# Two-layer block mixing retention, windowed attention, pooling and a gated recurrence

A Trainium2 kernel in Tile, and a series of changes to it. Each change is traced through the code, then its result is given.

Each of two layers normalizes the tokens in three column chunks, projects them with weights and activations split into a rounded high part and a remainder, and mixes them in four branches, pooling, recurrence, retention and windowed attention. Every projection is three matmul products per 128-row block, gathered in PSUM by the Tensor engine in written order, while the Scalar, Vector and GpSimd engines evacuate, split and gate. The mixers are generators on a list, advanced by `pump` between the chunks of the projections so that their work fills gaps. Tiles come from tagged pools with fixed slot counts, such as 17 for `vp`, 10 for `wp`, 12 for `hp` and 3 for `pp`. Semaphores derived from each tile's earlier reads and writes order the engines and the DMAs.

## The inputs

The reference program's inputs, by name, type and shape:

~~~text
x_prompt: float32 [1, 1024, 1024]
x_sample: float32 [8, 4, 1024]
state_ret: float32 [2, 8, 4, 32, 64]
cache_swa_k: float32 [2, 8, 128, 2, 64]
cache_swa_v: float32 [2, 8, 128, 2, 64]
state_pool: float32 [2, 8, 15, 256]
state_hgrn: float32 [2, 8, 4, 64, 64]
w_in: float32 [2, 1024, 7680]
w_branch: float32 [2, 1280, 1024]
w_out: float32 [2, 1024, 1024]
g_pre: float32 [2, 1024]
g_post: float32 [2, 1024]
attn_sink: float32 [2, 8]
w_pool: float32 [2, 4, 64, 64]
pool_scale: float32 [2, 256]
g_hgrn: float32 [2, 256]
lower_bounds: float32 [2, 256]
~~~

## The kernel

This version passes the check below. Parts that the changes do not touch are left out, as marked.

~~~python
import math
from contextlib import ExitStack
import numpy as np
import concourse.bass as bass
import concourse.tile as tile
from concourse import mybir
F32 = mybir.dt.float32
F32R = mybir.dt.float32r
U8 = mybir.dt.uint8
AF = mybir.ActivationFunctionType
ALU = mybir.AluOpType
AX = mybir.AxisListType
DEPTH = 2
DM = 1024
SEQ = 1024
NB = 8
NS = 4
T = SEQ + NB * NS
KT = DM // 128
CH = [(0, 400), (400, 400), (800, 256)]
EPS = 1e-6
NEG = -1e30
RD, RA, RB = 1.0, 0.8, 0.85
T_QD, T_FD, T_ID, T_UC, T_ZC, T_QA, T_KA, T_VA, T_ZD, T_QB, T_KB, T_VB, T_ZA, T_ZB, T_G = (
    0, 2, 4, 6, 8, 10, 11, 12, 14, 16, 20, 21, 22, 24, 28)
CV = (4, 4, 4, 4, 0, 0, 0, 0)
NX, XM = 2, (1, 4)
BR_NK = {"A": 2, "B": 4, "C": 2, "D": 2}
BR_OFF = {"A": 0, "B": 2, "C": 6, "D": 8}
BR_IDX = {"A": 0, "B": 1, "C": 2, "D": 3}
def build(tc, nc, I, O):
    ctx = ExitStack()
    with ctx, tc.manual_schedule(engines={mybir.EngineType.PE}):
        _build(ctx, tc, nc, I, O)
def _build(ctx, tc, nc, I, O):
    cp = ctx.enter_context(tc.tile_pool(name="cp", bufs=1))
    vp = ctx.enter_context(tc.tile_pool(name="vp", bufs=17))
    np_ = ctx.enter_context(tc.tile_pool(name="np", bufs=5))
    wp = ctx.enter_context(tc.tile_pool(name="wp", bufs=10))
    hp = ctx.enter_context(tc.tile_pool(name="hp", bufs=12))
    wt = ctx.enter_context(tc.tile_pool(name="wt", bufs=2))
    sm = ctx.enter_context(tc.tile_pool(name="sm", bufs=14))
    pp = ctx.enter_context(tc.tile_pool(name="pp", bufs=3, space=bass.MemoryType.PSUM))
    pm = ctx.enter_context(tc.tile_pool(name="pm", bufs=5, space=bass.MemoryType.PSUM))
    dr = ctx.enter_context(tc.tile_pool(name="dr", bufs=1, space=bass.MemoryType.DRAM))
    def V(dt=F32, name="v"):
        return vp.tile([128, 2, T], dt, tag="v", name=name)
    def N(n=400, dt=F32, name="n"):
        return np_.tile([128, n], dt, tag="n", name=name)
    def W(shape=(128, 512), dt=F32, name="w"):
        return wp.tile(list(shape), dt, tag="w", name=name)
    def H(shape=(128, 256), dt=F32, name="h"):
        return hp.tile(list(shape), dt, tag="h", name=name)
    def S(n, name="s"):
        return sm.tile([128, n], F32, tag="s", name=name)
    def PP(shape, name="ps"):
        return pp.tile(list(shape), F32, tag="p", name=name)
    def PM(shape, name="pq"):
        return pm.tile(list(shape), F32, tag="m", name=name)
    mm = nc.tensor.matmul
    vec = nc.vector
    act = nc.scalar
    gp = nc.gpsimd
    dma = nc.sync.dma_start
    ident = cp.tile([128, 128], F32, name="ident")
    blk1 = cp.tile([128, 128], F32R, name="blk1")
    blk1f = blk1.bitcast(F32)
    one = cp.tile([128, 128], F32, name="one")
    eps = cp.tile([128, 1], F32, name="eps")
    lvm = cp.tile([128, 4, 64], U8, name="lvm")
    vec.memset(eps, EPS)
    vec.memset(one, 1.0)
    xv = [V(F32, "xv") for _ in range(4)]
    def load_x(c):
        c0, n = CH[c]
        for k in range(4):
            dma(xv[k][:, :, c0:c0 + n], I["x"][:, 2 * k:2 * k + 2, c0:c0 + n])
    load_x(2)
    def load_consts():
        dma(ident, I["ident"])
        lvf = W((128, 256), F32, "lvf")
        dma(lvf, I["lvm"].rearrange("p a b -> p (a b)"))
        vec.tensor_copy(lvm.rearrange("p a b -> p (a b)"), lvf)
        b0 = W((128, 128), F32, "b0")
        dma(b0, I["blk"])
        vec.tensor_copy(blk1, b0)
        dma(lbt, I["lower"])
        for p in range(2):
            mx = S(1, "lbm")
            vec.tensor_reduce(mx, lbt[:, p, :], axis=AX.X, op=ALU.max, negate=True)
            ex = S(DEPTH, "lbe")
            act.activation(ex, lbt[:, p, :], AF.Exp, bias=mx)
            su = S(1, "lbs")
            vec.tensor_reduce(su, ex, axis=AX.X, op=ALU.add)
            vec.reciprocal(su, su)
            vec.tensor_scalar(ex, ex, su, None, op0=ALU.mult)
            for l in range(1, DEPTH):
                vec.tensor_add(ex[:, l:l + 1], ex[:, l:l + 1], ex[:, l - 1:l])
            for l in range(DEPTH):
                vec.tensor_sub(lb[:, l, p:p + 1], ex[:, l:l + 1], ex[:, 0:1])
        vec.tensor_scalar(omlb, lb, -1.0, 1.0, op0=ALU.mult, op1=ALU.add)
        for t_, n_ in ((gpost, "gpost"), (psc, "psc"), (ghg, "ghg"), (sink, "sink"), (sinks, "sinks")):
            dma(t_, I[n_])
        dma(bm, I["bm"])
        yield
    lbt = cp.tile([128, 2, DEPTH], F32, name="lbt")
    lb = cp.tile([128, DEPTH, 2], F32, name="lb")
    omlb = cp.tile([128, DEPTH, 2], F32, name="omlb")
    gpre = cp.tile([128, DEPTH, KT], F32, name="gpre")
    gpost = cp.tile([128, DEPTH, KT], F32, name="gpost")
    psc = cp.tile([128, DEPTH, 2], F32, name="psc")
    ghg = cp.tile([128, DEPTH, 2], F32, name="ghg")
    sink = cp.tile([128, DEPTH, 8], F32, name="sink")
    sinks = cp.tile([128, DEPTH, 2], F32, name="sinks")
    dma(gpre, I["gpre"])
    bm = cp.tile([32, 8], F32, name="bm")
    xmid = dr.tile([128, KT, T], F32, name="xmid")
    oA = dr.tile([128, DEPTH, 2, T], F32, name="oA")
    wend = []
    weights = {}
    wseq, wpos, wnext = [], {}, [0]
    def plan_w(key, src, n):
        wpos[key] = len(wseq)
        wseq.append((key, src, n))
    def load_w(key, src, n):
        if n <= 512:
            raw, hi, lo = W((128, n), F32, "br"), W((128, n), F32R, "bh"), W((128, n), F32R, "bl")
        else:
            raw = wt.tile([128, n], F32, tag="r", name="wr", bufs=1)
            hi = wt.tile([128, n], F32R, tag="h", name="wh", bufs=2)
            lo = wt.tile([128, n], F32R, tag="l", name="wl", bufs=2)
        dma(raw, src)
        act.copy(hi, raw)
        vec.tensor_sub(lo, raw, hi.bitcast(F32))
        weights[key] = (hi.rearrange("p (k m) -> p k m", m=128), lo.rearrange("p (k m) -> p k m", m=128))
    def prefetch(n):
        while wnext[0] < min(n, wend[-1]):
            load_w(*wseq[wnext[0]])
            wnext[0] += 1
    def get_w(key):
        if key in wpos:
            prefetch(wpos[key] + 1)
        return weights.pop(key)
    def load_halves(hi, lo, src):
        for h in range(2):
            sl = slice(512 * h, 512 * h + 512)
            raw = W((128, 512), F32, "wor")
            dma(raw, src[:, sl])
            act.copy(hi[:, sl], raw)
            vec.tensor_sub(lo[:, sl], raw, hi[:, sl].bitcast(F32))
    def load_v(key, src):
        v = V(F32R, "wv").rearrange("p a b -> p (a b)")
        hi, lo = v[:, 0:1024], v[:, 1024:2048]
        load_halves(hi, lo, src)
        weights[key] = [x.rearrange("p (k m) -> p k m", m=128) for x in (hi, lo)]
    def mm3(ps, w, n, hi, lo, nk):
        whi, wlo = w
        for k in range(nk):
            mm(ps, whi[:, k, :], hi(k), start=(k == 0), stop=False)
            mm(ps, whi[:, k, :], lo(k), start=False, stop=False)
            mm(ps, wlo[:, k, :], hi(k), start=False, stop=(k == nk - 1))
    def split(dhi, dlo, src):
        act.copy(dhi, src)
        vec.tensor_sub(dlo, src, dhi.bitcast(F32))
    def rms_rstd(ssum, n):
        ps = PM((128, n), "msps")
        mm(ps, one, ssum, start=True, stop=True)
        act.activation(ssum, ps, AF.Sqrt, bias=eps, scale=1.0 / DM)
        vec.reciprocal(ssum, ssum)
    def norm_stats(n, xk, rs):
        ps = PM((128, n), "msps")
        for k in range(KT):
            sq = W((128, n), F32, "sq")
            act.activation(sq, xk(k), AF.Square)
            mm(ps, one, sq, start=(k == 0), stop=(k == KT - 1))
        yield
        act.activation(rs, ps, AF.Sqrt, bias=eps, scale=1.0 / DM)
        vec.reciprocal(rs, rs)
    def norm_apply(l, c, xk, rs, hT):
        c0, n = CH[c]
        for k in range(KT):
            xs = xk(k)
            (gp if k % 2 else vec).tensor_mul(xs, xs, rs)
            hi = hT[0][k // 2][:, k % 2, c0:c0 + n]
            lo = hT[1][k // 2][:, k % 2, c0:c0 + n]
            g = gpre[:, l, k:k + 1]
            act.activation(hi, xs, AF.Copy, scale=g)
            vec.scalar_tensor_tensor(lo, xs, g, hi.bitcast(F32), op0=ALU.mult, op1=ALU.subtract)
            if k % 2:
                yield
    def new_hT():
        return ([V(F32R, "hhi") for _ in range(4)], [V(F32R, "hlo") for _ in range(4)])
    def pack(n, count, dt, name):
        per = 2 * T // n
        out = []
        while count - len(out) >= per or (count - len(out)) * n > 512:
            t = V(dt, name).rearrange("p a b -> p (a b)")
            out += [t[:, i * n:(i + 1) * n] for i in range(min(per, count - len(out)))]
        while len(out) < count:
            out.append(W((128, n), dt, name))
        return out
    def kview(tiles, c0, n):
        return lambda k: tiles[k // 2][:, k % 2, c0:c0 + n]
    class Layer:
        pass
    def w_in_src(l, t):
        return I["w_in"][l, t]
    def w_br_src(l, i, m):
        o, k = BR_OFF[i], BR_NK[i]
        return I["w_br"][l, m][:, o * 128:(o + k) * 128]
    def swap_rope(raw, dst, tab, mask, n):
        sh = N(n, F32, "ropesh")
        vec.stream_shuffle(sh, raw, mask)
        gp.tensor_mul(sh, sh, tab[:, 1, :])
        vec.tensor_mul(dst, raw, tab[:, 0, :])
        vec.tensor_add(dst, dst, sh)
    MASK_A = [(i + 16) % 32 for i in range(32)]
    MASK_B = [8 + i for i in range(8)] + [i for i in range(8)] + list(range(16, 32))
    def head_norm(src, g):
        prev = None
        items = [(p, c0, n) for p in range(2) for c0, n in CH]
        for it in items + [None]:
            if prev is not None:
                (p, c0, n), sq, (qh, ql) = prev
                v = src[:, p, c0:c0 + n]
                ps = PM((128, n), "hn")
                mm(ps, blk1, qh, start=True, stop=False)
                mm(ps, blk1, ql, start=False, stop=True)
                act.activation(sq, ps, AF.Sqrt, bias=eps, scale=1.0 / 64)
                vec.reciprocal(sq, sq)
                if g is None:
                    vec.tensor_mul(v, v, sq)
                else:
                    vec.scalar_tensor_tensor(v, v, g[p], sq, op0=ALU.mult, op1=ALU.mult)
            if it is not None:
                p, c0, n = it
                sq = W((128, n), F32, "hsq")
                act.activation(sq, src[:, p, c0:c0 + n], AF.Square)
                qh, ql = W((128, n), F32R, "hqh"), W((128, n), F32R, "hql")
                act.copy(qh, sq)
                gp.tensor_sub(ql, sq, qh.bitcast(F32))
                prev = (it, sq, (qh, ql))
            yield
    def mix_D(l, Q, F, VT):
        SBD = H((128, 2, 128), F32, "SBD")
# ... lines 246 to 249 left out
        LV = (4, 8, 16, 32)
# ... lines 251 to 272 left out
        def delta_mm(prs, nb):
            out = []
            for prh, prl in prs:
                ps = PM((128, nb, 10), "dps")
                psf = ps.rearrange("p n s -> p (n s)")
                mm(psf, blk1, prh, start=True, stop=False)
                mm(psf, blk1, prl, start=False, stop=True)
                out.append(ps)
            return out
        def delta_out(pss, Vj, nb):
            v4 = Vj.rearrange("p a (n f) -> p a n f", f=4)
            tmp = H((128, 2, nb, 4), F32, "dtmp")
# ... lines 285 to 294 left out
            return tmp
        def double(P, Sx, h, n):
            Pv = P.rearrange("p a (n f) -> p (a n) f", f=2 * h)
            Sv = Sx.rearrange("p a (n f) -> p (a n) f", f=2 * h)
            nb = 2 * n // (2 * h)
            vec.tensor_mul(Sv[:, :, 0:h], Sv[:, :, 0:h], Pv[:, :, 2 * h - 1:2 * h].to_broadcast([128, nb, h]))
            vec.tensor_mul(Pv[:, :, h:2 * h], Pv[:, :, h:2 * h], Pv[:, :, h - 1:h].to_broadcast([128, nb, h]))
        class Chunk:
            pass
        def views(s0, n):
            return Q[:, :, s0:s0 + n], F[:, :, s0:s0 + n], VT[:, :, s0:s0 + n]
# ... lines 306 to 335 left out
        def scores(c):
            X = [PM((128, 4, 2, 64), f"X{i}") for i in range(2)]
            for li in range(4):
                for p in range(2):
                    for h2 in range(2):
                        sl = slice(64 * h2, 64 * h2 + 64)
                        mm(X[h2][:, li, p, :], c.Kl[li // 2][sl, li % 2, p, :], Ql[sl, li, p, :], start=True, stop=True)
            Y = [PM((128, 2, 64), f"Y{i}") for i in range(2)]
            for p in range(2):
                for h2 in range(2):
                    sl = slice(64 * h2, 64 * h2 + 64)
                    mm(Y[h2][0:64, p, :], c.L[sl, 1, p, :], c.L[sl, 0, p, :], start=True, stop=True)
            for h2 in range(2):
                act.copy(sc[0:64, :, h2, 64:128], Y[h2][0:64])
            for li, h in enumerate(LV):
                mk = lvm[:, li:li + 1, :].to_broadcast([128, 2, 64]).rearrange("p a (n f) -> p a n f", f=h)
                for h2 in range(2):
                    dst = sc[:, :, h2, :].rearrange("p a (n f) -> p a n f", f=2 * h)[:, :, :, h:2 * h]
                    vec.copy_predicated(dst, mk, X[h2][:, li].rearrange("p a (n f) -> p a n f", f=h))
            tp = PM((128, 2, 256), "tpD")
            for p in range(2):
                nc.tensor.transpose(tp[:, 0, p * 128:(p + 1) * 128], c.V[:, p, :], ident)
            for p in range(2):
                nc.tensor.transpose(tp[:, 1, p * 128:(p + 1) * 128], c.S[:, p, :], ident)
            c.vn = H((128, 256), F32, "vnD")
            c.kdn = H((128, 256), F32, "kdnD")
            act.copy(c.vn, tp[:, 0])
            act.copy(c.kdn, tp[:, 1])
# ... lines 364 to 415 left out
        K = H((128, 2, 32), F32, "Kd")
        P = H((128, 2, 32), F32, "Pd")
# ... lines 418 to 468 left out
    def mix_C(l, U, CX):
        inv = H((128, 2, 16), F32, "invc")
        iw = H((128, 2), F32, "invw")
        dma(inv, I["invc"])
        dma(iw, I["invw"])
        wb = H((128, 2, 128), F32, "wpool")
        gp.memset(wb, 0.0)
        for t in range(2):
            for g in range(2):
                dma(wb[64 * g:64 * g + 64, t, 64 * g:64 * g + 64], I["w_pool"][l, 2 * t + g])
        dma(O["pool_p"][l], U[:, :, SEQ - 15:SEQ])
        ext = H((128, 2, 8, 16), F32, "ext_h")
        dma(ext[:, :, :, 1:16], I["st_pool"][l])
        yield
        for t in range(2):
            X, Y = CX[:, 0, :], CX[:, 1, :]
            u = U[:, t, :]
            ex = H((128, 8, 20), F32, "ext")
            vec.memset(ex[:, :, 0:1], 0.0)
            vec.tensor_copy(ex[:, :, 1:16], ext[:, t, :, 1:16])
            vec.tensor_copy(ex[:, :, 16:20], u[:, SEQ:T].rearrange("p (b t) -> p b t", t=4))
            dma(O["pool_s"][l, :, t], ex[:, :, 5:20])
            xs, ys = H((128, 8, 20), F32, "xs"), H((128, 8, 20), F32, "ys")
            def dbl(dst, src, sh, sl):
                vec.tensor_add(dst[sl, sh:SEQ], src[sl, sh:SEQ], src[sl, 0:SEQ - sh])
                vec.tensor_copy(dst[sl, 0:sh], src[sl, 0:sh])
            def dbs(dst, src, sh, lo, sl):
                vec.tensor_add(dst[sl, :, lo:20], src[sl, :, lo:20], src[sl, :, lo - sh:20 - sh])
            a, lo_, hi_ = slice(0, 128), slice(0, 64), slice(64, 128)
            dbl(X, u, 1, a)
            dbs(xs, ex, 1, 1, a)
            if t == 0:
                dbl(Y, X, 2, hi_)
                dbs(ys, xs, 2, 3, hi_)
            else:
                dbl(Y, X, 2, a)
                dbs(ys, xs, 2, 3, a)
                yield
                dbl(X, Y, 4, a)
                dbs(xs, ys, 4, 7, a)
                dbl(Y, X, 8, hi_)
                dbs(ys, xs, 8, 15, hi_)
            yield
            for sl, src, srs in ((lo_, X, xs), (hi_, Y, ys)):
                i16 = W((128, 16), F32, "i16")
                vec.tensor_mul(i16[sl], src[sl, 0:16], inv[sl, t, :])
                vec.tensor_sub(X[sl, 0:16], i16[sl], u[sl, 0:16])
                vec.scalar_tensor_tensor(X[sl, 16:SEQ], src[sl, 16:SEQ], iw[sl, t:t + 1], u[sl, 16:SEQ],
                                         op0=ALU.mult, op1=ALU.subtract)
                vec.scalar_tensor_tensor(X[sl, SEQ:T].rearrange("p (b t) -> p b t", t=4), srs[sl, :, 16:20],
                                         iw[sl, t:t + 1], ex[sl, :, 16:20], op0=ALU.mult, op1=ALU.subtract)
            yield
            for c0, n in CH:
                ps = PM((128, n), "psC")
                mm(ps, wb[:, t, :], X[:, c0:c0 + n], start=True, stop=True)
                act.activation(u[:, c0:c0 + n], ps, AF.Copy, scale=psc[:, l, t:t + 1])
            yield
    def mix_A(l, QK, VT):
# ... lines 527 to 532 left out
        SBD = H((128, 256), F32, "SBDA")
# ... lines 534 to 538 left out
        def prep(j):
            c = Chunk()
            c.j, s0 = j, 128 * j
            c.V, c.q, c.k = VT[:, :, s0:s0 + 128], QK[:, 0, s0:s0 + 128], QK[:, 1, s0:s0 + 128]
            for h in range(4):
                sl = slice(32 * h, 32 * h + 32)
                gp.tensor_copy(qb[sl, h % 2, :], c.q[sl])
            c.qd = H((128, 128), F32, "qdA")
            gp.tensor_mul(c.qd, c.q, qk[:, 0, :])
            return c
        def scores(c):
            sps = [PM((128, 2, 128), "spsA") for _ in range(2)]
            for pr in range(2):
                rl = slice(64 * pr, 64 * pr + 64)
                mm(sps[pr].rearrange("p h t -> p (h t)"), c.k[rl], qb[rl].rearrange("p h t -> p (h t)"),
                   start=True, stop=True)
            tps = PM((128, 3, 128), "tpA")
            for p in range(2):
                nc.tensor.transpose(tps[:, p, :], c.V[:, p, :], ident)
            nc.tensor.transpose(tps[:, 2, :], c.k, ident)
            c.Pm = W((128, 4, 128), F32, "PmA")
            for pr in range(2):
                vec.tensor_mul(c.Pm[:, 2 * pr:2 * pr + 2], sps[pr], dm[:, 2 * pr:2 * pr + 2])
            c.vn = H((128, 256), F32, "vnA")
            act.copy(c.vn, tps[:, 0:2, :].rearrange("p a b -> p (a b)"))
            c.kdn = H((128, 128), F32, "kdnA")
            vec.tensor_mul(c.kdn, tps[:, 2, :], qk[:, 1, :])
# ... lines 566 to 624 left out
        vn = H((32, 256), F32, "vnAs")
        act.copy(vn, tps[:, 0:2, :].rearrange("p a b -> p (a b)"))
        kdn = H((32, 128), F32, "kdnAs")
        vec.tensor_mul(kdn, tps[:, 2, :], kds)
        vms = []
        for h in range(4):
            vm = W((32, 8, 64), F32, "vmA")
            vec.tensor_mul(vm, vn[:, 64 * h:64 * h + 64].unsqueeze(1).to_broadcast([32, 8, 64]),
                           bm.unsqueeze(2).to_broadcast([32, 8, 64]))
            vms.append(vm)
        yield
        opi = PM((128, 2, 32), "opiAs")
        for p in range(2):
            for h2 in range(2):
                h = 2 * p + h2
                mm(opi[64 * h2:64 * h2 + 64, p, :], vn[:, 64 * h:64 * h + 64], Pm[:, h, :], start=True, stop=True)
        act.copy(Vj, opi)
        ops = PM((64, 8, 4, 4), "opsAs")
        for b in range(NB):
            mm(ops[:, b], St[:, b, :], qd[:, :, 4 * b:4 * b + 4], start=True, stop=True)
        for h in range(4):
            v = Vj[64 * (h % 2):64 * (h % 2) + 64, h // 2, :].rearrange("p (b t) -> p b t", t=4)
            vec.tensor_add(v, v, ops[:, :, h, :])
        yield
        kvp = PM((128, 8, 64), "kvAs")
        for h in range(4):
            mm(kvp[32 * h:32 * h + 32].rearrange("p b e -> p (b e)"), kdn[:, 32 * h:32 * h + 32],
               vms[h].rearrange("p b e -> p (b e)"), start=True, stop=True)
        vec.scalar_tensor_tensor(St, St, cd[:, 1:2], kvp, op0=ALU.mult, op1=ALU.add)
        dma(O["ret_s"][l], St)
        yield
        yield from head_norm(VT, None)
        dma(oA[:, l], VT)
    def softmax(ps_list, S_list, mask, sk, rows, nk):
        ng = sum(s.shape[1] for s in S_list)
        mx = S(ng, "mx")
        o = 0
        for ps, s in zip(ps_list, S_list):
            g = s.shape[1]
            vec.tensor_tensor(s, ps, mask.unsqueeze(1).to_broadcast([128, g, nk]), op=ALU.add)
            vec.tensor_reduce(mx[:, o:o + g], s, axis=AX.X, op=ALU.max)
            o += g
        nm = S(ng, "nm")
        vec.tensor_tensor(mx, mx, sk, op=ALU.max)
        vec.tensor_scalar(nm, mx, -1.0, None, op0=ALU.mult)
        es = S(ng, "es")
        vec.tensor_add(es, sk, nm)
        act.activation(es, es, AF.Exp)
        den = S(ng, "den")
        o = 0
        for s in S_list:
            for g in range(s.shape[1]):
                act.activation(s[:, g, :], s[:, g, :], AF.Exp, bias=nm[:, o:o + 1], accum_out=den[:, o:o + 1])
                o += 1
        vec.tensor_add(den, den, es)
        vec.reciprocal(den, den)
        o = 0
        for s in S_list:
            for g in range(s.shape[1]):
                vec.tensor_scalar(s[:, g, :], s[:, g, :], den[:, o:o + 1], None, op0=ALU.mult)
                o += 1
    def mix_B(l, QB, KV):
        msk = H((128, 256), F32, "swam")
        dma(msk, I["swam"])
        dma(O["k_p"][l], KV[:, 0, SEQ - 128:SEQ])
        vts = H((128, 2, 32), F32, "vts")
# ... lines 691 to 693 left out
        def prep(t):
            u = Unit()
            u.j, u.kv = divmod(t, 2)
            s0 = 128 * u.j
            if u.kv == 0:
                tp = PM((128, 128), "vtpB")
                nc.tensor.transpose(tp, KV[:, 1, s0:s0 + 128], ident)
                act.copy(KV[:, 1, s0:s0 + 128], tp)
            u.k0, u.nk = (s0 - 128, 256) if u.j else (0, 128)
            a = slice(64 * u.kv, 64 * u.kv + 64)
            b = slice(64 - 64 * u.kv, 128 - 64 * u.kv)
            u.Q = []
            for pr in range(2):
                qs = H((128, 2, 128), F32R, "QS")
                src = QB[pr][a, :, s0:s0 + 128]
                act.copy(qs[a], src)
                vec.tensor_sub(qs[b], src, qs[a].bitcast(F32))
                u.Q.append(qs)
            kh, kl = H((128, u.nk), F32R, "KSh"), H((128, u.nk), F32R, "KSl")
            src = KV[a, 0, u.k0:u.k0 + u.nk]
            act.copy(kh[a], src)
            act.copy(kh[b], src)
            vec.tensor_sub(kl[a], src, kh[a].bitcast(F32))
            vec.tensor_sub(kl[b], src, kh[a].bitcast(F32))
            u.K = (kh, kl)
            return u
        def scores(u):
            u.S, pss = [], []
            for pr in range(2):
                ps = PM((128, 2, u.nk), "spsB")
                for g in range(2):
                    mm(ps[:, g, :], u.Q[pr][:, g, :], u.K[0], start=True, stop=False)
                    mm(ps[:, g, :], u.Q[pr][:, g, :], u.K[1], start=False, stop=True)
                pss.append(ps)
                u.S.append(W((128, 2, u.nk), F32, "SB"))
            softmax(pss, u.S, msk[:, 256 - u.nk:256], sink[:, l, 4 * u.kv:4 * u.kv + 4], 128, u.nk)
        def trans(u):
            u.PT = []
            for hf in range(u.nk // 128):
                tp = PM((128, 4, 128), "ptp")
                for g in range(4):
                    nc.tensor.transpose(tp[:, g, :], u.S[g // 2][:, g % 2, hf * 128:hf * 128 + 128], ident)
                PT = W((128, 512), F32, "PT")
                if hf:
                    act.copy(PT, tp.rearrange("p g q -> p (g q)"))
                else:
                    vec.tensor_copy(PT, tp.rearrange("p g q -> p (g q)"))
                u.PT.append(PT)
        def outs(us):
            u = us[0]
            s0 = 128 * u.j
            ops = PM((128, 4, 128), "opsB")
            for hf in range(u.nk // 128):
                for kv in range(2):
                    sl = slice(64 * kv, 64 * kv + 64)
                    mm(ops[sl].rearrange("p g q -> p (g q)"),
                       KV[:, 1, u.k0 + hf * 128:u.k0 + hf * 128 + 128][:, sl], us[kv].PT[hf],
                       start=(hf == 0), stop=(hf == u.nk // 128 - 1))
            act.copy(QB[0][:, :, s0:s0 + 128], ops[:, 0:2, :])
            vec.tensor_copy(QB[1][:, :, s0:s0 + 128], ops[:, 2:4, :])
        us = []
# ... lines 755 to 774 left out
        vns = H((32, 128), F32, "vns")
        act.copy(vns, tp)
        dma(O["v_sn"][l], vns)
        mks = H((128, 132), F32, "swas")
        dma(mks, I["swas"])
        bmb = H((128, 2, 8), F32, "bmB")
        dma(bmb, I["bmB"])
        qs = H((128, 4, 4, 8), F32, "qs")
        for pr in range(2):
            vec.tensor_copy(qs[:, :, 2 * pr:2 * pr + 2, :], QB[pr][:, :, SEQ:T].rearrange("p g (c t) -> p c g t", t=8))
        yield
        Ss = []
        for kv in range(2):
            sl = slice(64 * kv, 64 * kv + 64)
            ps = PM((128, 2, 132), "spsBs")
            for b in range(NB):
                r = 32 * (b % 4)
                mm(ps[r:r + 32, b // 4, :], qs[sl, b // 2].rearrange("p g t -> p (g t)"), Ks[sl, b, :],
                   start=True, stop=True)
            Sx = W((128, 2, 132), F32, "SBs")
            sk = sinks[:, l, kv:kv + 1].to_broadcast([128, 2])
            softmax([ps], [Sx], mks, sk, 128, 132)
            pn = H((128, 2, 8, 4), F32, "pn")
            vec.tensor_mul(pn, Sx[:, :, 128:132].unsqueeze(2).to_broadcast([128, 2, 8, 4]),
                           bmb.unsqueeze(3).to_broadcast([128, 2, 8, 4]))
            Ss.append((Sx, pn))
            yield
        yield
        PTs = []
        for Sx, pn in Ss:
            tc_ = PM((128, 2, 128), "ptcs")
            tn = PM((32, 2, 128), "ptns")
            for hf in range(2):
                nc.tensor.transpose(tc_[:, hf, :], Sx[:, hf, 0:128], ident)
                nc.tensor.transpose(tn[:, hf, :], pn[:, hf].rearrange("p b t -> p (b t)"), ident)
            PTc = H((128, 2, 128), F32, "PTc")
            PTn = H((32, 2, 128), F32, "PTn")
            act.copy(PTc, tc_)
            vec.tensor_copy(PTn, tn)
            PTs.append((PTc, PTn))
        yield
        osp = PM((128, 2, 128), "osB")
        for kv in range(2):
            sl = slice(64 * kv, 64 * kv + 64)
            PTc, PTn = PTs[kv]
            for hf in range(2):
                mm(osp[sl, hf, :], vns[:, sl], PTn[:, hf, :], start=True, stop=False)
                for r in range(4):
                    b = 4 * hf + r
                    mm(osp[sl, hf, 32 * r:32 * r + 32], Vs[:, b, sl], PTc[:, hf, 32 * r:32 * r + 32],
                       start=False, stop=(r == 3))
        ov = osp.rearrange("p f (a r g c t) -> p (f a) r g c t", a=2, r=2, g=4, c=2)
        for r2 in range(2):
            for g in range(4):
                dst = QB[g // 2][:, g % 2, SEQ:T].rearrange("p (x r t) -> p x r t", r=2, t=4)
                vec.tensor_copy(dst[:, :, r2, :], ov[:, :, r2, g, r2, :])
        yield
    def list_gen(*gs):
        for g in gs:
            yield from g
    side = []
    phase = [0.0]
    def step():
        while side:
            try:
                next(side[0])
                return
            except StopIteration:
                side.pop(0)
    def pump(rate=1.0):
        phase[0] += rate
        while phase[0] >= 1.0:
            step()
            phase[0] -= 1.0
    def drain(g=None):
        while side and (g is None or g in side):
            step()
    def unit(L, w, consume, c):
        c0, n = CH[c]
        ps = PP((128, n), "pj")
        mm3(ps, w, n, kview(L.hT[0], c0, n), kview(L.hT[1], c0, n), KT)
        consume(ps, c0, n)
    def proj(L, l, t, consume, rate=1):
        w = get_w(("in", l, t))
        prefetch(wpos["in", l, t] + 2)
        for c in range(3):
            unit(L, w, consume, c)
            pump(rate)
    def run(g, n=None):
        k = 0
        for _ in g:
            k += 1
            if k == n:
                return
    def proj_first(L, l, ts, consumes, order, gens):
        ws = [get_w(("in", l, t)) for t in ts]
        for c in order:
            run(gens[c])
            for i, (w, f) in enumerate(zip(ws, consumes)):
                unit(L, w, f, c)
                for g in gens.get((c, i), ()):
                    run(g, 1)
        prefetch(wpos["in", l, T_QD] + 1)
    def z_phase(L, l, i, tbase, o_of, Y, rate):
        nk = BR_NK[i]
        for t in range(nk):
            def cons(ps, c0, n, t=t):
                sg = N(n, F32, "zsg")
                yh, yl = [y[t // 2][:, t % 2, c0:c0 + n] for y in Y]
                if i == "A":
                    act.activation(sg, ps, AF.Tanh, scale=0.5)
                    vec.scalar_tensor_tensor(sg, sg, 1.0, ps, op0=ALU.add, op1=ALU.mult)
                    gp.tensor_mul(sg, sg, o_of(t, c0, n))
                    act.activation(yh, sg, AF.Copy, scale=0.25)
                    vec.scalar_tensor_tensor(yl, sg, 0.25, yh.bitcast(F32), op0=ALU.mult, op1=ALU.subtract)
                else:
                    act.activation(sg, ps, AF.Sigmoid)
                    vec.tensor_mul(sg, ps, sg)
                    gp.tensor_mul(sg, sg, o_of(t, c0, n))
                    split(yh, yl, sg)
            proj(L, l, tbase + t, cons, rate)
    def gates(L, l, i, Y, first, last, rate, hook=None):
        nk = BR_NK[i]
        for m in range(KT):
# ... lines 899 to 911 left out
            for c0, n in CH:
# ... lines 913 to 933 left out
                pump(rate)
    def newY(nk):
        h = max(1, nk // 2)
        return ([V(F32R, "yhi") for _ in range(h)], [V(F32R, "ylo") for _ in range(h)])
    def plan(l):
        tiles = lambda t, n: [plan_w(("in", l, t + i), w_in_src(l, t + i), 1024) for i in range(n)]
        def g(i):
            for m in range(KT):
                t = T_G + 8 * BR_IDX[i] + m
                if BR_NK[i] == 2:
                    plan_w(("in", l, t), I["w_g" + i][l, m], 1280)
                else:
                    tiles(t, 1)
                    plan_w(("br", l, i, m), I["w_brB"][l, m], 512)
# ... lines 948 to 961 left out
    XADD = ((0, 1) * 4, (0, 1) * 4, (0, 1) * 4)
    def post(l, c, outs, ssum, stats, xt):
# ... lines 964 to 968 left out
        for m in range(KT):
# ... lines 970 to 972 left out
            if not last:
                if m == 0:
                    act.activation(s2, outs[m], AF.Square)
                else:
                    sq = N(n, F32, "sq")
                    act.activation(sq, outs[m], AF.Square)
                    vec.tensor_add(s2, s2, sq)
            if m % 2:
                yield
# ... lines 982 to 984 left out
    def layer(l, hT, order, gens):
        L = Layer()
        L.hT = hT
        L.acc = []
        def c_qd(t):
            def f(ps, c0, n):
                sg = N(n, F32, "qsg")
                act.activation(sg, ps, AF.Sigmoid)
                vec.tensor_mul(Q[:, t, c0:c0 + n], ps, sg)
            return f
        def c_fd(t):
            def f(ps, c0, n):
                sg = N(n, F32, "fsg")
                act.activation(sg, ps, AF.Sigmoid)
                vec.tensor_scalar(F[:, t, c0:c0 + n], sg, omlb[:, l, t:t + 1], lb[:, l, t:t + 1],
                                  op0=ALU.mult, op1=ALU.add)
            return f
        def c_copy(dst):
            def f(ps, c0, n):
                act.copy(dst[:, c0:c0 + n], ps)
            return f
        def c_rope(dst, tab, mask, scale=None):
            def f(ps, c0, n):
                raw = N(n, F32, "roperaw")
                act.activation(raw, ps, AF.Copy, scale=1.0 if scale is None else scale)
                swap_rope(raw, dst[:, c0:c0 + n], tab[:, :, c0:c0 + n], mask, n)
            return f
        def load_oA(t, c0, n):
            o = N(n, F32, "oAl")
            dma(o, oA[:, l, t, c0:c0 + n])
            return o
        U, VD = V(F32, "U"), V(F32, "VD")
        proj_first(L, l, [T_UC, T_UC + 1, T_ID, T_ID + 1][:2 + NX],
                   [c_copy(x[:, t, :]) for x in (U, VD) for t in range(2)][:2 + NX], order, gens)
        CX = V(F32, "CX")
        gC = mix_C(l, U, CX)
        side.append(gC)
        Q, F = V(F32, "Q"), V(F32, "F")
        for t in range(2):
            proj(L, l, T_QD + t, c_qd(t))
        for t in range(2):
            proj(L, l, T_FD + t, c_fd(t))
        for t in range(NX, 2):
            proj(L, l, T_ID + t, c_copy(VD[:, t, :]))
        drain()
        side.append(mix_D(l, Q, F, VD))
        Y = newY(2)
        z_phase(L, l, "C", T_ZC, lambda t, c0, n: U[:, t, c0:c0 + n], Y, RD)
        gates(L, l, "C", Y, True, False, RD)
        tabA = V(F32, "tabA")
        dma(tabA, I["ropeA"])
        QK, VA = V(F32, "QK"), V(F32, "VA")
        proj(L, l, T_QA, c_rope(QK[:, 0, :], tabA, MASK_A))
        proj(L, l, T_KA, c_rope(QK[:, 1, :], tabA, MASK_A))
        for t in range(2):
            proj(L, l, T_VA + t, c_copy(VA[:, t, :]))
        drain()
        side.append(mix_A(l, QK, VA))
        Y = newY(2)
        z_phase(L, l, "D", T_ZD, lambda t, c0, n: VD[:, t, c0:c0 + n], Y, RA)
        gates(L, l, "D", Y, False, False, RA)
        drain()
        tabB = V(F32, "tabB")
        dma(tabB, I["ropeB"])
        QB, KV = [V(F32, "QB0"), V(F32, "QB1")], V(F32, "KV")
        for g in range(4):
            proj(L, l, T_QB + g, c_rope(QB[g // 2][:, g % 2, :], tabB, MASK_B, scale=0.125))
        proj(L, l, T_KB, c_rope(KV[:, 0, :], tabB, MASK_B))
        proj(L, l, T_VB, c_copy(KV[:, 1, :]))
        side.append(mix_B(l, QB, KV))
        Y = newY(2)
# ... lines 1056 to 1058 left out
        Y = newY(4)
# ... lines 1060 to 1062 left out
        def conv(c):
            c0, n = CH[c]
            parts = pack(n, 2 * KT, F32R, "mT")
            mT.append((parts[0::2], parts[1::2]))
            for m in range(KT):
                split(parts[2 * m], parts[2 * m + 1], L.acc[m // 2][:, m % 2, c0:c0 + n])
                yield
# ... lines 1070 to 1074 left out
        def app(c):
            yield from norm_apply(l + 1, c, lambda k: allouts[c][k], stats[c], nh)
# ... lines 1077 to 1080 left out
        for c, (c0, n) in enumerate(CH):
# ... lines 1082 to 1085 left out
            for m in range(KT):
# ... lines 1087 to 1099 left out
                else:
                    sq = N(n, F32, "osq")
                    act.activation(sq, ps, AF.Square)
                    vec.tensor_add(ssum, ssum, sq)
                outs.append(om)
                if c == 0:
                    run(conv12, CV[m])
                elif 0 < m < 6 or (m == 6 and c == 1):
                    run(posts[c - 1], 1)
                if c == 2 and m % 2 and not last:
                    run(apps[0], 1)
                if c == 2 and m in XM[:NX] and not last:
                    t = T_ID + XM.index(m)
                    load_v(("in", l + 1, t), w_in_src(l + 1, t))
            if c == 0 and not last:
                wend.append(len(wseq))
                prefetch(wpos["in", l + 1, T_UC] + 2)
            xsrc = I["x"] if l == 0 else xmid[:, :, :]
            xt = []
            while len(xt) < KT:
                k = len(xt)
                g = min(2 * T // n, KT - k)
                t = V(F32, "xt").rearrange("p a b -> p (a b)")[:, 0:g * n].rearrange("p (k n) -> p k n", n=n)
                dma(t, xsrc[:, k:k + g, c0:c0 + n])
                xt += [t[:, i, :] for i in range(g)]
            posts[c] = post(l, c, outs, ssum, stats, xt)
        if last:
            run(posts[1])
            run(posts[2])
            return None, None, None
        gens = {0: apps[0], 1: apps[1], 2: apps[2],
                (0, 0): [posts[1], posts[2]], (1, 0): [posts[2]] * 4, (1, NX): [posts[2]]}
        return nh, (0, 1, 2), gens
    for l in range(DEPTH):
        plan(l)
        if l == 0:
            wend.append(len(wseq))
    hT = new_hT()
    order = (2, 0, 1)
    xk = lambda c: (lambda k: xv[k // 2][:, k % 2, CH[c][0]:CH[c][0] + CH[c][1]])
    rs = {c: W((128, CH[c][1]), F32, "rs") for c in order}
    st = {c: norm_stats(CH[c][1], xk(c), rs[c]) for c in order}
    gens = {c: norm_apply(0, c, xk(c), rs[c], hT) for c in order}
    run(st[2])
    prefetch(1)
    load_x(0)
    run(st[0], 1)
    run(gens[2])
    prefetch(2)
    run(st[0])
    load_x(1)
    for t in range(NX):
        load_v(("in", 0, T_ID + t), w_in_src(0, T_ID + t))
    gens[2, 1] = [st[1]] * 2
    gens[1, 1] = [load_consts()]
    for l in range(DEPTH):
        hT, order, gens = layer(l, hT, order, gens)
    drain()
def _constants():
    f = np.float32
    C = {}
    C["ident"] = np.eye(128, dtype=f)
    blk = np.kron(np.eye(2), np.ones((64, 64)))
    C["blk"] = blk.astype(f)
    pos = np.concatenate([np.arange(SEQ), np.tile(SEQ + np.arange(NS), NB)]).astype(f)
    def rope_tab(theta, half, d_of):
        inv = np.power(f(theta), -np.arange(half, dtype=f) / f(half)).astype(f)
        tab = np.zeros((128, 2, T), f)
        for p in range(128):
            d = d_of(p)
            if d < 2 * half:
                ang = (pos * inv[d % half]).astype(f).astype(np.float64)
                tab[p, 0] = np.cos(ang)
                tab[p, 1] = np.sin(ang) * (-1.0 if d < half else 1.0)
            else:
                tab[p, 0] = 1.0
        return tab
    C["ropeA"] = rope_tab(10000.0, 16, lambda p: p % 32)
    C["ropeB"] = rope_tab(500000.0, 8, lambda p: p % 64)
    lg = np.log1p(-np.power(2.0, -5.0 - np.arange(4))).astype(np.float64)
    sc = 32.0 ** -0.5
# ... lines 1181 to 1228 left out
def prepare(inp):
    g = {k: np.asarray(v) for k, v in inp.items()}
    A = dict(_constants())
# ... lines 1232 to 1262 left out
OUTS = {
# ... lines 1264 to 1292 left out
def kernel(**inputs):
    import concourse.bacc as _bacc
    from concourse.bass_utils import run_bass_kernel_spmd as _run
    nc = _bacc.Bacc("TRN2", target_bir_lowering=False, num_devices=1)
    arrays = prepare(inputs)
    I = {k: nc.dram_tensor("in_" + k, v.shape, mybir.dt.from_np(v.dtype), kind="ExternalInput").ap()
         for k, v in arrays.items()}
    O = {k: nc.dram_tensor("out_" + k, s, F32, kind="ExternalOutput").ap() for k, s in OUTS.items()}
    with tile.TileContext(nc) as tc:
        build(tc, nc, I, O)
    r = _run(nc, [{"in_" + k: v for k, v in arrays.items()}], core_ids=[0])
    return finish({k: np.asarray(r.results[0]["out_" + k]) for k in OUTS})
~~~

## The check

Each version is built for the chip and then run in the instruction-level simulator with its race detector on. The run must end, and the outputs must be finite and agree with the reference within bounds. A version can fail by a data race (a PSUM bank conflict among them), a semaphore race, a deadlock, NaN or inf, wrong values, a read of memory that it has not written, or a refusal by the build. The simulator fills memory that was never written with NaN and refuses most reads of bytes that still belong to an earlier tile. Tile gives a tile its slot at its first write; tiles of one tag take their slots in the order in which the code first writes them, while other ready work may be reordered; a deadlock over slots is found when the kernel is built.

## Change 1, to the kernel above

~~~diff
--- before.py
+++ after.py
@@ -102,6 +102,8 @@
         for t_, n_ in ((gpost, "gpost"), (psc, "psc"), (ghg, "ghg"), (sink, "sink"), (sinks, "sinks")):
             dma(t_, I[n_])
         dma(bm, I["bm"])
+        vec.tensor_scalar(nsink, sink, -1.0, None, op0=ALU.mult)
+        vec.tensor_scalar(nsinks, sinks, -1.0, None, op0=ALU.mult)
         yield
     lbt = cp.tile([128, 2, DEPTH], F32, name="lbt")
     lb = cp.tile([128, DEPTH, 2], F32, name="lb")
@@ -112,6 +114,8 @@
     ghg = cp.tile([128, DEPTH, 2], F32, name="ghg")
     sink = cp.tile([128, DEPTH, 8], F32, name="sink")
     sinks = cp.tile([128, DEPTH, 2], F32, name="sinks")
+    nsink = cp.tile([128, DEPTH, 8], F32, name="nsink")
+    nsinks = cp.tile([128, DEPTH, 2], F32, name="nsinks")
     dma(gpre, I["gpre"])
     bm = cp.tile([32, 8], F32, name="bm")
     xmid = dr.tile([128, KT, T], F32, name="xmid")
@@ -655,18 +659,16 @@
         yield
         yield from head_norm(VT, None)
         dma(oA[:, l], VT)
-    def softmax(ps_list, S_list, mask, sk, rows, nk):
+    def softmax(ps_list, S_list, mask, sk, nsk, nk):
         ng = sum(s.shape[1] for s in S_list)
-        mx = S(ng, "mx")
+        nm = S(ng, "nm")
         o = 0
         for ps, s in zip(ps_list, S_list):
             g = s.shape[1]
-            vec.tensor_tensor(s, ps, mask.unsqueeze(1).to_broadcast([128, g, nk]), op=ALU.add)
-            vec.tensor_reduce(mx[:, o:o + g], s, axis=AX.X, op=ALU.max)
-            o += g
-        nm = S(ng, "nm")
-        vec.tensor_tensor(mx, mx, sk, op=ALU.max)
-        vec.tensor_scalar(nm, mx, -1.0, None, op0=ALU.mult)
+            for i in range(g):
+                vec.tensor_tensor_reduce(s[:, i, :], ps[:, i, :], mask, -1.0, nsk(o), op0=ALU.add, op1=ALU.min,
+                                         accum_out=nm[:, o:o + 1])
+                o += 1
         es = S(ng, "es")
         vec.tensor_add(es, sk, nm)
         act.activation(es, es, AF.Exp)
@@ -674,7 +676,7 @@
         o = 0
         for s in S_list:
             for g in range(s.shape[1]):
-                act.activation(s[:, g, :], s[:, g, :], AF.Exp, bias=nm[:, o:o + 1], accum_out=den[:, o:o + 1])
+                act.activation(s[:, g, :], s[:, g, :], AF.Exp, bias=nm[:, o:o + 1], scale=-1.0, accum_out=den[:, o:o + 1])
                 o += 1
         vec.tensor_add(den, den, es)
         vec.reciprocal(den, den)
@@ -712,9 +714,9 @@
             kh, kl = H((128, u.nk), F32R, "KSh"), H((128, u.nk), F32R, "KSl")
             src = KV[a, 0, u.k0:u.k0 + u.nk]
             act.copy(kh[a], src)
-            act.copy(kh[b], src)
             vec.tensor_sub(kl[a], src, kh[a].bitcast(F32))
-            vec.tensor_sub(kl[b], src, kh[a].bitcast(F32))
+            dma(kh[b].bitcast(F32), kh[a].bitcast(F32))
+            dma(kl[b].bitcast(F32), kl[a].bitcast(F32))
             u.K = (kh, kl)
             return u
         def scores(u):
@@ -726,7 +728,8 @@
                     mm(ps[:, g, :], u.Q[pr][:, g, :], u.K[1], start=False, stop=True)
                 pss.append(ps)
                 u.S.append(W((128, 2, u.nk), F32, "SB"))
-            softmax(pss, u.S, msk[:, 256 - u.nk:256], sink[:, l, 4 * u.kv:4 * u.kv + 4], 128, u.nk)
+            softmax(pss, u.S, msk[:, 256 - u.nk:256], sink[:, l, 4 * u.kv:4 * u.kv + 4],
+                    lambda o: nsink[:, l, 4 * u.kv + o:4 * u.kv + o + 1], u.nk)
         def trans(u):
             u.PT = []
             for hf in range(u.nk // 128):
@@ -793,7 +796,7 @@
                    start=True, stop=True)
             Sx = W((128, 2, 132), F32, "SBs")
             sk = sinks[:, l, kv:kv + 1].to_broadcast([128, 2])
-            softmax([ps], [Sx], mks, sk, 128, 132)
+            softmax([ps], [Sx], mks, sk, lambda o: nsinks[:, l, kv:kv + 1], 132)
             pn = H((128, 2, 8, 4), F32, "pn")
             vec.tensor_mul(pn, Sx[:, :, 128:132].unsqueeze(2).to_broadcast([128, 2, 8, 4]),
                            bmb.unsqueeze(3).to_broadcast([128, 2, 8, 4]))
~~~

The change fuses `softmax`'s mask add and maximum into `tensor_tensor_reduce` with negated sinks, scales Exp by -1.0, and fills `kh[b]` and `kl[b]` by DMA. Two things are to be checked: whether `s` and `nm` leave the reduce with signs that make Exp yield score minus maximum, and whether `kh[b]` and `kl[b]` hold the same values as `kh[a]` and `kl[a]` when `scores` reads them.

The reduce adds `ps` and `mask` (`op0=ALU.add`), multiplies by `-1.0` into `s`, and folds `s` with `op1=ALU.min` from `nsk(o)` into `nm[:, o:o + 1]`. So `s` is minus the masked score, and `nm` is the least of minus sink and minus scores, which is minus the maximum. Exp with `scale=-1.0` then sees score minus maximum, at most 0; a key masked with `NEG = -1e30` gives 0. `es` adds `sk` and `nm`, sink minus maximum, on the same base. `load_consts` fills `nsink` and `nsinks` after the DMAs of the sinks.

`kh[a]` comes from `act.copy(kh[a], src)` and `kl[a]` from `vec.tensor_sub(kl[a], src, kh[a].bitcast(F32))`, 64 partitions each. Each `dma` has `bitcast(F32)` on both sides, so it moves already rounded bits unchanged to the other 64 partitions. The replaced lines computed the same two values from `src`. The DMAs wait for those writers, and the matmuls on `u.K[0]` and `u.K[1]` read all 128 partitions, so they wait for the DMAs' completion.

Verdict: it passes the check.

Result: the version passed the check.

## Change 2, on top of change 1

~~~diff
--- before.py
+++ after.py
@@ -676,7 +676,7 @@
         o = 0
         for s in S_list:
             for g in range(s.shape[1]):
-                act.activation(s[:, g, :], s[:, g, :], AF.Exp, bias=nm[:, o:o + 1], scale=-1.0, accum_out=den[:, o:o + 1])
+                act.activation(s[:, g, :], s[:, g, :], AF.Exp, bias=nm[:, o:o + 1], accum_out=den[:, o:o + 1])
                 o += 1
         vec.tensor_add(den, den, es)
         vec.reciprocal(den, den)
@@ -709,7 +709,7 @@
                 qs = H((128, 2, 128), F32R, "QS")
                 src = QB[pr][a, :, s0:s0 + 128]
                 act.copy(qs[a], src)
-                vec.tensor_sub(qs[b], src, qs[a].bitcast(F32))
+                gp.tensor_sub(qs[b], src, qs[a].bitcast(F32))
                 u.Q.append(qs)
             kh, kl = H((128, u.nk), F32R, "KSh"), H((128, u.nk), F32R, "KSl")
             src = KV[a, 0, u.k0:u.k0 + u.nk]
~~~

The change drops `scale=-1.0` from the Exp activation in `softmax` and moves the subtraction that fills `qs[b]` from `vec` to `gp`. Two things are to be checked: whether `gp.tensor_sub` may read partitions `a` and write partitions `b` with the right result, and whether the sign of `s` left by `tensor_tensor_reduce` suits an unscaled Exp with bias `nm`.

`src` is `QB[pr][a, :, s0:s0 + 128]` and `qs` an `hp` tile, both SBUF, which GpSimd can reach. With `u.kv` = 0 both inputs lie on partitions 0 to 63 and `qs[b]` on 64 to 127, 64 of each. The Trainium skill, "SBUF — State Buffer", says a compute engine, GpSimd included, takes each operand's partitions from dim 0 of that operand's own pattern. The shifted output is therefore legal and holds the same remainder.

In the version it starts from, `vec.tensor_tensor_reduce` multiplies the sum of `ps` and `mask` by `-1.0`, so `s` holds minus the masked score. `nm` is the minimum of those and of minus the sink, hence minus the maximum. Without the scale the exponent is `s` plus `nm`: minus score minus maximum.

A key masked with `NEG = -1e30` stands in `s` as +1e30. Adding `nm` leaves about 1e30, far beyond the 88.7 at which fp32 Exp overflows, so the activation writes infinity for every forbidden key.

Verdict: it produces NaN or inf.

Result: the version produced NaN or inf.

~~~text
NonfiniteError: dt.float32@SB_6227_set:[[256, 128], [1, 128]]_acted has 8128 nonfinite elements, 49.609375%
~~~

## Change 3, to the kernel above

~~~diff
--- before.py
+++ after.py
@@ -674,7 +674,7 @@
         o = 0
         for s in S_list:
             for g in range(s.shape[1]):
-                act.activation(s[:, g, :], s[:, g, :], AF.Exp, bias=nm[:, o:o + 1], accum_out=den[:, o:o + 1])
+                act.activation(s[:, g, :], s[:, g, :], AF.Exp, bias=nm[:, o:o + 1], scale=-1.0, accum_out=den[:, o:o + 1])
                 o += 1
         vec.tensor_add(den, den, es)
         vec.reciprocal(den, den)
~~~

The change adds `scale=-1.0` to the Exp activation that turns the scores in `softmax` into weights and sums them into `den`. Two things are to be checked: whether the sign of `s` at that point makes the scaled Exp with bias `nm` equal the exponential of score minus maximum, and whether the sums in `den` are on the same footing as `es` when the two are added.

Three lines fix the signs. The mask add writes score plus mask into `s` unnegated; `vec.tensor_tensor(mx, mx, sk, op=ALU.max)` completes the maximum; `vec.tensor_scalar(nm, mx, -1.0, None, op0=ALU.mult)` negates it. The old exponent, `s` plus `nm`, was score minus maximum and never above 0. With `scale=-1.0` it is minus score minus maximum. For a key masked with `NEG = -1e30` the product is +1e30, and `nm` does not change that magnitude. Exp in fp32 overflows past about 88.7, so the activation's output in `s` is infinite at each forbidden key.

`es` is built by `vec.tensor_add(es, sk, nm)` and an unscaled Exp, giving the exponential of sink minus maximum, at most 1. `den` takes the scaled activation's `accum_out`, a row sum that includes the infinities. The two are on different footings: `vec.tensor_add(den, den, es)` keeps infinity, its reciprocal is 0, and 0 times infinity is NaN. The Exp output in `s` is nonfinite before that add.

Verdict: it produces NaN or inf.

Result: the version produced NaN or inf.

~~~text
NonfiniteError: dt.float32@SB_6223_set:[[256, 128], [1, 128]]_acted has 8128 nonfinite elements, 49.609375%
~~~

## Change 4, to the kernel above

~~~diff
--- before.py
+++ after.py
@@ -68,8 +68,11 @@
     one = cp.tile([128, 128], F32, name="one")
     eps = cp.tile([128, 1], F32, name="eps")
     lvm = cp.tile([128, 4, 64], U8, name="lvm")
+    gpre = cp.tile([128, DEPTH, KT], F32, name="gpre")
+    dma(gpre, I["gpre"])
     vec.memset(eps, EPS)
     vec.memset(one, 1.0)
+    act.activation(S(1, "warm"), eps, AF.Sqrt)
     xv = [V(F32, "xv") for _ in range(4)]
     def load_x(c):
         c0, n = CH[c]
@@ -106,13 +109,11 @@
     lbt = cp.tile([128, 2, DEPTH], F32, name="lbt")
     lb = cp.tile([128, DEPTH, 2], F32, name="lb")
     omlb = cp.tile([128, DEPTH, 2], F32, name="omlb")
-    gpre = cp.tile([128, DEPTH, KT], F32, name="gpre")
     gpost = cp.tile([128, DEPTH, KT], F32, name="gpost")
     psc = cp.tile([128, DEPTH, 2], F32, name="psc")
     ghg = cp.tile([128, DEPTH, 2], F32, name="ghg")
     sink = cp.tile([128, DEPTH, 8], F32, name="sink")
     sinks = cp.tile([128, DEPTH, 2], F32, name="sinks")
-    dma(gpre, I["gpre"])
     bm = cp.tile([32, 8], F32, name="bm")
     xmid = dr.tile([128, KT, T], F32, name="xmid")
     oA = dr.tile([128, DEPTH, 2, T], F32, name="oA")
@@ -167,14 +168,32 @@
         mm(ps, one, ssum, start=True, stop=True)
         act.activation(ssum, ps, AF.Sqrt, bias=eps, scale=1.0 / DM)
         vec.reciprocal(ssum, ssum)
+    def raw_apply(c, xk, hT):
+        c0, n = CH[c]
+        for k in range(KT):
+            hi = hT[0][k // 2][:, k % 2, c0:c0 + n]
+            lo = hT[1][k // 2][:, k % 2, c0:c0 + n]
+            g = gpre[:, 0, k:k + 1]
+            act.activation(hi, xk(k), AF.Copy, scale=g)
+            vec.scalar_tensor_tensor(lo, xk(k), g, hi.bitcast(F32), op0=ALU.mult, op1=ALU.subtract)
     def norm_stats(n, xk, rs):
+        per = 2 * T // n
+        v = V(F32, "sqv").rearrange("p a b -> p (a b)")
+        sqs = [v[:, i * n:(i + 1) * n] for i in range(min(per, KT))]
+        sqs += [W((128, n), F32, "sq") for _ in range(KT - len(sqs))]
+        for k in range(KT):
+            act.activation(sqs[k], xk(k), AF.Square)
+        yield
         ps = PM((128, n), "msps")
         for k in range(KT):
-            sq = W((128, n), F32, "sq")
-            act.activation(sq, xk(k), AF.Square)
-            mm(ps, one, sq, start=(k == 0), stop=(k == KT - 1))
-        yield
-        act.activation(rs, ps, AF.Sqrt, bias=eps, scale=1.0 / DM)
+            q = slice(32 * (k % 4), 32 * (k % 4) + 32)
+            mm(ps[q], one[:, q], sqs[k], start=(k < 4), stop=(k >= 4))
+        part = N(n, F32, "mspart")
+        act.copy(part, ps)
+        yield
+        ps = PM((128, n), "mssum")
+        mm(ps, one, part, start=True, stop=True)
+        act.activation(rs, ps, AF.Sqrt, bias=eps, scale=1.0 / (32 * DM))
         vec.reciprocal(rs, rs)
     def norm_apply(l, c, xk, rs, hT):
         c0, n = CH[c]
@@ -849,10 +868,12 @@
     def drain(g=None):
         while side and (g is None or g in side):
             step()
-    def unit(L, w, consume, c):
+    def unit(L, w, consume, c, later=False):
         c0, n = CH[c]
         ps = PP((128, n), "pj")
         mm3(ps, w, n, kview(L.hT[0], c0, n), kview(L.hT[1], c0, n), KT)
+        if later:
+            return lambda: consume(ps, c0, n)
         consume(ps, c0, n)
     def proj(L, l, t, consume, rate=1):
         w = get_w(("in", l, t))
@@ -1014,8 +1035,11 @@
             dma(o, oA[:, l, t, c0:c0 + n])
             return o
         U, VD = V(F32, "U"), V(F32, "VD")
-        proj_first(L, l, [T_UC, T_UC + 1, T_ID, T_ID + 1][:2 + NX],
-                   [c_copy(x[:, t, :]) for x in (U, VD) for t in range(2)][:2 + NX], order, gens)
+        if l == 0:
+            first0(L, U, VD)
+        else:
+            proj_first(L, l, [T_UC, T_UC + 1, T_ID, T_ID + 1][:2 + NX],
+                       [c_copy(x[:, t, :]) for x in (U, VD) for t in range(2)][:2 + NX], order, gens)
         CX = V(F32, "CX")
         gC = mix_C(l, U, CX)
         side.append(gC)
@@ -1135,23 +1159,61 @@
         if l == 0:
             wend.append(len(wseq))
     hT = new_hT()
-    order = (2, 0, 1)
+    order = gens = None
     xk = lambda c: (lambda k: xv[k // 2][:, k % 2, CH[c][0]:CH[c][0] + CH[c][1]])
-    rs = {c: W((128, CH[c][1]), F32, "rs") for c in order}
-    st = {c: norm_stats(CH[c][1], xk(c), rs[c]) for c in order}
-    gens = {c: norm_apply(0, c, xk(c), rs[c], hT) for c in order}
-    run(st[2])
-    prefetch(1)
-    load_x(0)
-    run(st[0], 1)
-    run(gens[2])
-    prefetch(2)
-    run(st[0])
-    load_x(1)
-    for t in range(NX):
-        load_v(("in", 0, T_ID + t), w_in_src(0, T_ID + t))
-    gens[2, 1] = [st[1]] * 2
-    gens[1, 1] = [load_consts()]
+    rs = {c: W((128, CH[c][1]), F32, "rs") for c in (2, 0, 1)}
+    st = {c: norm_stats(CH[c][1], xk(c), rs[c]) for c in (2, 0, 1)}
+    na = {c: norm_apply(0, c, xk(c), rs[c], hT) for c in (2, 0, 1)}
+    def first0(L, U, VD):
+        raw_apply(2, xk(2), hT)
+        prefetch(1)
+        run(st[2], 1)
+        for t in range(NX):
+            load_v(("in", 0, T_ID + t), w_in_src(0, T_ID + t))
+        prefetch(2)
+        load_x(0)
+        load_x(1)
+        ws = [get_w(("in", 0, t)) for t in (T_UC, T_ID, T_ID + 1, T_UC + 1)]
+        dst = (U[:, 0, :], VD[:, 0, :], VD[:, 1, :], U[:, 1, :])
+        def scaled(i, c):
+            def f(ps, c0, n):
+                vec.tensor_mul(dst[i][:, c0:c0 + n], ps, rs[c])
+            return f
+        def plain(i):
+            def f(ps, c0, n):
+                act.copy(dst[i][:, c0:c0 + n], ps)
+            return f
+        u0 = unit(L, ws[0], scaled(0, 2), 2, later=True)
+        run(st[2], 1)
+        u1 = unit(L, ws[1], scaled(1, 2), 2, later=True)
+        run(st[2])
+        u0()
+        u1()
+        raw_apply(0, xk(0), hT)
+        unit(L, ws[2], scaled(2, 2), 2)
+        run(st[0], 1)
+        unit(L, ws[3], scaled(3, 2), 2)
+        run(st[0], 1)
+        u0 = unit(L, ws[0], scaled(0, 0), 0, later=True)
+        run(st[0])
+        u0()
+        run(st[1], 2)
+        unit(L, ws[1], scaled(1, 0), 0)
+        run(st[1])
+        run(na[1], 2)
+        unit(L, ws[2], scaled(2, 0), 0)
+        run(na[1])
+        unit(L, ws[3], scaled(3, 0), 0)
+        run(na[0], 2)
+        unit(L, ws[0], plain(0), 1)
+        run(na[0])
+        unit(L, ws[1], plain(1), 1)
+        run(load_consts())
+        run(na[2], 2)
+        unit(L, ws[2], plain(2), 1)
+        run(na[2])
+        unit(L, ws[3], plain(3), 1)
+        prefetch(wpos["in", 0, T_QD] + 1)
     for l in range(DEPTH):
         hT, order, gens = layer(l, hT, order, gens)
     drain()
~~~

The change starts layer 0 with `first0`, which projects unnormalized chunks 2 and 0 and scales the results by `rs`, and sums squares by quadrant in `norm_stats`. Two things are to be checked: whether every unit on those chunks reads raw `hT` and a finished `rs[c]` before `norm_apply` rewrites `hT`, and whether the four accumulation groups sharing `ps` stay independent and total 32 times the sum.

`raw_apply` writes chunk 2 of `hT` before its four units and chunk 0 before its own four. `norm_stats` writes `rs` only after its second yield. `u0()` and `u1()` follow the third call, `run(st[2])`, and the other two chunk 2 units come later still. For chunk 0, `u0()` follows the last `run(st[0])`, and three units follow that. `run(na[0], 2)` stands after `unit(L, ws[3], scaled(3, 0), 0)`, and `run(na[2], 2)` later yet, so `norm_apply` rewrites neither chunk early. `rs` is one factor per column, so it commutes with the projection. At most two deferred `ps` tiles hold two of the three `pp` slots.

Quadrant `k % 4` of `ps` gets two matmuls: `k` below 4 starts, `k` plus 4 accumulates. A row of `ps` is at most 1600 bytes, inside one bank. The Trainium skill, "PSUM — Partial Sum Buffer", limits a start's clearing to the bank and the quadrants written, so the groups are independent. Each quadrant holds its partial sum on 32 rows; `mm(ps, one, part, start=True, stop=True)` totals 32 times the sum, and `scale=1.0 / (32 * DM)` divides it out.

Verdict: it passes the check.

Result: the version passed the check.

## Change 5, on top of change 4

~~~diff
--- before.py
+++ after.py
@@ -1194,9 +1194,8 @@
         run(st[0], 1)
         unit(L, ws[3], scaled(3, 2), 2)
         run(st[0], 1)
-        u0 = unit(L, ws[0], scaled(0, 0), 0, later=True)
+        unit(L, ws[0], scaled(0, 0), 0)
         run(st[0])
-        u0()
         run(st[1], 2)
         unit(L, ws[1], scaled(1, 0), 0)
         run(st[1])
~~~

The change makes the chunk 0 `unit` call for `ws[0]` consume its result at once, instead of through `u0()` after the last `run(st[0])`. Two things are to be checked: whether the steps of `st[0]` already run have written `rs[0]` when `scaled(0, 0)` reads it, and whether `ps` is complete and its `pp` slot can be released in the new order.

`norm_stats` has two `yield` lines. The first stretch squares the chunk; the second forms the quadrant sums and copies them to `part`; only the third writes `rs`, by `act.activation(rs, ps, AF.Sqrt, bias=eps, scale=1.0 / (32 * DM))` and the reciprocal. Before the changed line, `run(st[0], 1)` has been called twice, so exactly two stretches of `st[0]` have been issued. `unit` now calls `consume` at once, and `vec.tensor_mul(dst[i][:, c0:c0 + n], ps, rs[c])` with `c` = 0 is issued ahead of the third stretch, which the next line, `run(st[0])`, starts. Dependencies follow issue order, so this read has no writer to wait for; the Sqrt that follows can only be ordered after it.

`ps` itself is complete: `mm3` issues its 24 matmuls before `consume`, and the multiply waits for them. Its `pp` slot is released by that single reader, sooner than with a deferred call, so three slots suffice. What breaks is `rs[0]`, read as a multiplier before any instruction has written it.

Verdict: it reads memory that it has not written, or goes out of bounds.

Result: the version read memory that it had not written, or went out of bounds.

~~~text
RuntimeError: Attempt to read data for sbuf tensor rs_125 (id: 35) accessed memory that's uninitialized
~~~

## Change 6, on top of change 1

~~~diff
--- before.py
+++ after.py
@@ -709,7 +709,7 @@
                 qs = H((128, 2, 128), F32R, "QS")
                 src = QB[pr][a, :, s0:s0 + 128]
                 act.copy(qs[a], src)
-                vec.tensor_sub(qs[b], src, qs[a].bitcast(F32))
+                gp.tensor_sub(qs[b], src, qs[a].bitcast(F32))
                 u.Q.append(qs)
             kh, kl = H((128, u.nk), F32R, "KSh"), H((128, u.nk), F32R, "KSl")
             src = KV[a, 0, u.k0:u.k0 + u.nk]
~~~

The change moves the subtraction that fills `qs[b]` in `mix_B`'s `prep` from the Vector engine to GpSimd. Two things are to be checked: whether `gp.tensor_sub` may read `src` and `qs[a]` on partitions `a` and write `qs[b]` on the other 64 with the right result, and whether both halves of `qs` are complete before the matmuls in `scores` read them.

`src` is a slice of `QB[pr]`, a `vp` tile, and `qs` an `hp` tile; neither is PSUM, which GpSimd cannot reach. With `u.kv` = 0 the inputs are partitions 0 to 63 and the output 64 to 127, 256 elements on each of 64 partitions. The Trainium skill, "SBUF — State Buffer", says a compute engine, GpSimd among them, takes an operand's partitions from dim 0 of its own pattern. The output therefore has its own start, and partition i lands on 64 + i. `gp.tensor_sub(ql, sq, qh.bitcast(F32))` in `head_norm` already makes an F32R remainder on this engine.

`act.copy(qs[a], src)` writes one half, and the subtraction, which reads it, waits across engines. The slice of `QB` read here was last written by `vec.tensor_add(dst, dst, sh)`, so no input comes from an earlier GpSimd instruction. The matmuls read `u.Q[pr][:, g, :]`, all 128 partitions, and so depend on both writers. The first write of `qs` is still the Scalar copy, so the `hp` slots are taken in the same order.

Verdict: it passes the check.

Result: the version passed the check.

## Change 7, on top of change 4

~~~diff
--- before.py
+++ after.py
@@ -1183,12 +1183,10 @@
             def f(ps, c0, n):
                 act.copy(dst[i][:, c0:c0 + n], ps)
             return f
-        u0 = unit(L, ws[0], scaled(0, 2), 2, later=True)
+        unit(L, ws[0], scaled(0, 2), 2)
         run(st[2], 1)
-        u1 = unit(L, ws[1], scaled(1, 2), 2, later=True)
+        unit(L, ws[1], scaled(1, 2), 2)
         run(st[2])
-        u0()
-        u1()
         raw_apply(0, xk(0), hT)
         unit(L, ws[2], scaled(2, 2), 2)
         run(st[0], 1)
~~~

The change lets the first two chunk 2 `unit` calls in `first0` consume their results immediately, removing the deferred `u0()` and `u1()`. Two things are to be checked: whether `U` and `VD` can take their `vp` slots at the earlier first writes, and whether `rs[2]` has been written by `norm_stats` when `scaled(0, 2)` and `scaled(1, 2)` read it.

By this point of `first0`, the `vp` tiles first written are four `xv`, eight of `hT`, the `sqv` of `st[2]` and two `wv`: 15 of 17 slots. `U` then takes the sixteenth at `scaled(0, 2)` and `VD` the seventeenth at `scaled(1, 2)`. The two stretches of `st[2]` issued after the first unit write no new `vp` tile, so first writes keep their order and both tiles get slots.

`norm_stats` yields twice and touches `rs` only after the second `yield`, in the Sqrt activation and `vec.reciprocal(rs, rs)`. One `run(st[2], 1)` precedes the `unit` call on `ws[0]`, a second precedes the one on `ws[1]`, and `run(st[2])`, which issues the third stretch, follows both. `unit` now calls `consume` immediately, so `vec.tensor_mul(dst[i][:, c0:c0 + n], ps, rs[c])` with `c` = 2 is issued twice before any writer of `rs[2]`.

Dependencies follow issue order, so neither multiply waits for the Sqrt. The one for `ws[0]` comes first, after a single stretch, and reads `rs[2]` unwritten.

Verdict: it reads memory that it has not written, or goes out of bounds.

Result: the version read memory that it had not written, or went out of bounds.

~~~text
RuntimeError: Attempt to read data for sbuf tensor rs_124 (id: 34) accessed memory that's uninitialized
~~~
